# A change to a kernel

A Trainium2 kernel in Tile. Each change is traced through the code before it is run; then its result is given, and at the end why.

## The inputs

From the reference program:

~~~python
D_MODEL = 2048
BATCH = 1
SEQ = 256
DEPTH = 2
HEAD_DIM = 64
A_HEADS = 16
A_KV_HEADS = 2
A_REP = A_HEADS // A_KV_HEADS
A_WINDOW = 128
B_HEADS = 16
B_PATTERNS = ((128, 1), (512, 4), (2048, 16))
BLK = 128
NUM_BUCKETS = 32
REL_MAX_DISTANCE = 2048
N_ATTN_HEADS = A_HEADS + B_HEADS
A_WIDTH = A_HEADS * HEAD_DIM
A_KV_WIDTH = A_KV_HEADS * HEAD_DIM
B_WIDTH = B_HEADS * HEAD_DIM
EVEN_MIX = A_WIDTH + B_WIDTH
EVEN_IN = 2 * A_WIDTH + 2 * A_KV_WIDTH + 4 * B_WIDTH
C_WIDTH = 2 * D_MODEL
C_GROUPS = 16
C_GROUP_DIM = C_WIDTH // C_GROUPS
C_CHUNK = 128
C_IN = 3 * C_WIDTH
N_EVEN = (DEPTH + 1) // 2
N_ODD = DEPTH // 2
EPS = 1e-6
NEG = -1e30
SCALE = HEAD_DIM ** -0.5
kernel_name = 'hybrid_swa_dilated_sgu_trunk'
_first_inputs = setup_inputs
_drawn_inputs = setup_inputs
def setup_inputs(seed: int = 0) -> dict:
    key = jax.random.key(seed)
    ks = jax.random.split(key, 14)
    f32 = jnp.float32
    nrm = lambda k, shape, sc: jax.random.normal(k, shape, f32) * sc
    return {
        'x': nrm(ks[0], (BATCH, SEQ, D_MODEL), 1.0),
        'ev_ln_g': 1.0 + nrm(ks[1], (N_EVEN, D_MODEL), 0.01),
        'ev_w_in': nrm(ks[2], (N_EVEN, D_MODEL, EVEN_IN), D_MODEL ** -0.5),
        'ev_qk_g': 1.0 + nrm(ks[3], (N_EVEN, 4, HEAD_DIM), 0.01),
        'ev_sinks': nrm(ks[4], (N_EVEN, A_HEADS), 1.0),
        'ev_w_out': nrm(ks[5], (N_EVEN, EVEN_MIX, D_MODEL), EVEN_MIX ** -0.5),
        'od_ln_g': 1.0 + nrm(ks[6], (N_ODD, D_MODEL), 0.01),
        'od_w_in': nrm(ks[7], (N_ODD, D_MODEL, C_IN), D_MODEL ** -0.5),
        'od_v_g': 1.0 + nrm(ks[8], (N_ODD, C_WIDTH), 0.01),
        'od_w_s': nrm(ks[9], (N_ODD, C_GROUPS, C_CHUNK, C_CHUNK), C_CHUNK ** -0.5),
        'od_b_s': 1.0 + nrm(ks[10], (N_ODD, C_GROUPS, C_CHUNK), 0.01),
        'od_w_out': nrm(ks[11], (N_ODD, C_WIDTH, D_MODEL), C_WIDTH ** -0.5),
        'rel_bias': nrm(ks[12], (NUM_BUCKETS, N_ATTN_HEADS), 0.2),
    }
def setup_inputs(seed=0):
    import zlib
    import numpy as np
    out = dict(_first_inputs(seed))
    spreads = {}
    factors = {'ev_ln_g': 8.0,
     'ev_qk_g': 8.0,
     'ev_sinks': 7.087,
     'od_ln_g': 8.0,
     'od_v_g': 8.0,
     'od_b_s': 8.0}
    for name, (base, spread) in spreads.items():
        noise = np.random.default_rng([zlib.crc32(name.encode()), seed]).standard_normal(out[name].shape)
        drawn = base * np.exp(spread * noise) if base else spread * noise
        out[name] = __import__('jax').numpy.asarray(drawn.astype(out[name].dtype))
    for name, factor in factors.items():
        out[name] = (out[name] * factor).astype(out[name].dtype)
    return out
def setup_inputs(seed=0):
    import zlib
    import numpy as np
    out = dict(_drawn_inputs(seed))
    spreads = {}
    factors = {'ev_sinks': 4.726, 'od_ln_g': 3.608, 'od_v_g': 8.0, 'od_b_s': 7.08}
    for name, (base, spread) in spreads.items():
        noise = np.random.default_rng([zlib.crc32(name.encode()), seed]).standard_normal(out[name].shape)
        drawn = base * np.exp(spread * noise) if base else spread * noise
        out[name] = __import__('jax').numpy.asarray(drawn.astype(out[name].dtype))
    for name, factor in factors.items():
        out[name] = (out[name] * factor).astype(out[name].dtype)
    return out
~~~

## The kernel

This version passes the check below.

~~~python
from contextlib import ExitStack
import numpy as np
import concourse.bass as bass
import concourse.tile as tile
from concourse import mybir
from concourse._compat import with_exitstack
from concourse.masks import make_identity
F32 = mybir.dt.float32
F32R = mybir.dt.float32r
I32 = mybir.dt.int32
AF = mybir.ActivationFunctionType
ALU = mybir.AluOpType
AX = mybir.AxisListType
P = 128
S = 256
D = 2048
KT = D // P
DH = 64
EVEN_IN = 6400
CW = 4096
EPS = 1e-6
NEG = -1e30
SCALE = DH ** -0.5
NBUCKET = 32
MAXD = 2048
L1, L2, WAIT0, WQ, X0, XW = 3, 5, 20, 2, 4, 8
@with_exitstack
def trunk(ctx, tc, x, xT, ev_g, w_in0, w_kva, qk_g, sinks, w_out0, od_g, w_in1, v_g, w_sT, b_s,
          w_out1, bias, badd, tri, out):
    nc = tc.nc
    cons = ctx.enter_context(tc.tile_pool(name="cons", bufs=1))
    wpool = ctx.enter_context(tc.tile_pool(name="wpool", bufs=4))
    big = ctx.enter_context(tc.tile_pool(name="big", bufs=31))
    mid = ctx.enter_context(tc.tile_pool(name="mid", bufs=9))
    dram = ctx.enter_context(tc.tile_pool(name="dram", bufs=1, space=bass.MemoryType.DRAM))
    tiny = ctx.enter_context(tc.tile_pool(name="tiny", bufs=4))
    ps = ctx.enter_context(tc.tile_pool(name="ps", bufs=1, space=bass.MemoryType.PSUM))
    def c4(shape, name, dt=F32):
        return big.tile(shape, dt, tag="c4", name=name)
    def m2(shape, name):
        return mid.tile(shape, F32, tag="m2", name=name)
    uid = [0]
    def nm(s):
        uid[0] += 1
        return f"{s}{uid[0]}"
    banks = {"g": [0, 1, 2, 3], "s": [4, 5], "t": [6], "u": [7], "x": [5, 6], "m": [7],
             "p1": [0], "p5": [1], "p7": [2], "p6": [3], "p3": [4], "p2": [0], "p4": [3], "z": [1, 2, 4, 7]}
    turn = {}
    def psum(tag, bufs=1):
        n = turn[tag] = turn.get(tag, -1) + 1
        b = banks[tag][n % len(banks[tag])]
        return ps.tile([P, 512], F32, tag=f"b{b}", name=nm(tag))
    def rsqrt(xin, n, scale):
        a = tiny.tile([P, n], F32, tag=f"ra{n}", name=nm("ra"))
        nc.vector.tensor_scalar(a, xin, scale, EPS, op0=ALU.mult, op1=ALU.add)
        y = tiny.tile([P, n], F32, tag=f"ry{n}", name=nm("ry"))
        nc.vector.tensor_scalar(y.bitcast(I32), a.bitcast(I32), -0.5, float(0x5F3759DF),
                                op0=ALU.mult, op1=ALU.add)
        t = tiny.tile([P, n], F32, tag=f"rt{n}", name=nm("rt"))
        for _ in range(3):
            nc.vector.tensor_tensor(t, y, y, op=ALU.mult)
            nc.vector.scalar_tensor_tensor(t, t, -0.5, a, op0=ALU.mult, op1=ALU.mult)
            nc.vector.scalar_tensor_tensor(y, t, 1.5, y, op0=ALU.add, op1=ALU.mult)
        return y
    def wtile(w, kt, cw, fine=False):
        raw = wpool.tile([P, 2, 512], F32, tag="wraw", bufs=6, name=nm("wraw"))
        src = w[kt // 2].rearrange("p (k n) -> p k n", k=2)
        step = 1 if fine else 2
        for j in range(0, 2, step):
            nc.sync.dma_start(raw[:, j:j + step, :cw], src[:, j:j + step, :])
        hi = wpool.tile([P, 2, 512], F32R, tag="whi", name=nm("whi"))
        lo = wpool.tile([P, 2, 512], F32R, tag="wlo", name=nm("wlo"))
        for j in range(0, 2, step):
            js = slice(j, j + step)
            nc.scalar.copy(hi[:, js, :cw], raw[:, js, :cw])
            nc.vector.tensor_tensor(lo[:, js, :cw], raw[:, js, :cw], hi[:, js, :cw].bitcast(F32),
                                    op=ALU.subtract)
        return hi, lo
    def split(raw):
        hi = wpool.tile([P, 2, 512], F32R, tag="whi", name=nm("whi"))
        lo = wpool.tile([P, 2, 512], F32R, tag="wlo", name=nm("wlo"))
        nc.scalar.copy(hi, raw)
        nc.vector.tensor_tensor(lo, raw, hi.bitcast(F32), op=ALU.subtract)
        return hi, lo
    fillers = []
    def fill():
        while fillers:
            try:
                next(fillers[0])
                return
            except StopIteration:
                fillers.pop(0)
    def gemm(aT, nkt, w, cw, pre=None, last=None):
        tag = "z" if last else "g"
        acc = [(psum(tag), 0, 0, cw), (psum(tag), 1, 0, cw)]
        ends = {0: nkt - 1, 1: nkt - 3 if last else nkt - 1}
        for k0 in range(0, nkt, 2):
            if pre is not None:
                pre(k0)
            fine = pre is not None and k0 == 0
            whi, wlo = wtile(w, k0, cw, fine)
            if last and k0 == nkt - 2:
                last(acc.pop()[0])
                h = cw // 2
                acc += [(psum(tag), 1, 0, h), (psum(tag), 1, h, cw)]
            work = [(g, k) for g in acc for k in range(2)]
            if fine:
                work.sort(key=lambda t: t[1])
            for n, ((bank, tt, a, b), k) in enumerate(work):
                kt = k0 + k
                ah, al = aT(kt)
                sl = slice(tt * P, (tt + 1) * P)
                st, en = kt == 0, kt in (nkt - 1, ends[tt])
                if b - a < cw:
                    st = k == 0
                o = bank[:, :b - a]
                nc.tensor.matmul(o, ah[:, sl], whi[:, k, a:b], start=st, stop=False)
                nc.tensor.matmul(o, ah[:, sl], wlo[:, k, a:b], start=False, stop=False)
                nc.tensor.matmul(o, al[:, sl], whi[:, k, a:b], start=False, stop=en)
                if n % 2:
                    fill()
        return acc if last else [g[0] for g in acc]
    def quarter(aT, tt, odd):
        def get(j):
            h, l = aT(2 * j + odd)
            return h[:, tt * P:(tt + 1) * P], l[:, tt * P:(tt + 1) * P]
        return get
    def form(sT, f):
        def get(j):
            h, l = sT(j // 2)
            return h[:, f, j % 2, :], l[:, f, j % 2, :]
        return get
    def quarter_tile(w, c, k, b, name, pool=True):
        t = (c4([P, 2, 512], nm(name)) if pool else
             wpool.tile([P, 2, 512], F32, tag="wraw", bufs=6, name=nm(name)))
        eng = nc.gpsimd if pool else nc.sync
        eng.dma_start(t, w[c][b:b + 2, :, k * 512:(k + 1) * 512].rearrange("j p n -> p j n"))
        return t
    def product(bank, a, parts, s, start, stop):
        hi, lo = parts
        for r in range(2):
            ah, al = a(2 * s + r)
            nc.tensor.matmul(bank, ah, hi[:, r, :], start=start and r == 0, stop=False)
            nc.tensor.matmul(bank, ah, lo[:, r, :], start=False, stop=False)
            nc.tensor.matmul(bank, al, hi[:, r, :], start=False, stop=stop and r == 1)
        fill()
    def tiles(aT, singles):
        for w, c, kt0, nkt, take in singles:
            acc = [psum("x"), psum("x")]
            for k0 in range(kt0, kt0 + nkt, 2):
                whi, wlo = wtile(w[c], k0, 512)
                for tt in range(2):
                    for k in range(2):
                        ah, al = aT(k0 + k)
                        sl = slice(tt * P, (tt + 1) * P)
                        st, en = k0 + k == kt0, k0 + k == kt0 + nkt - 1
                        nc.tensor.matmul(acc[tt], ah[:, sl], whi[:, k, :], start=st, stop=False)
                        nc.tensor.matmul(acc[tt], ah[:, sl], wlo[:, k, :], start=False, stop=False)
                        nc.tensor.matmul(acc[tt], al[:, sl], whi[:, k, :], start=False, stop=en)
                    fill()
                last = k0 + 2 == kt0 + nkt
                if last:
                    take(c, acc)
                yield last
    def pair_first(aT, sT, w, c0, c1, blk, box):
        a = {"p1": quarter(aT, 0, 0), "p5": form(sT, 0), "p3": form(sT, 3), "p6": form(sT, 1),
             "p7": form(sT, 2)}
        bank = {}
        add = lambda o, i: nc.vector.tensor_tensor(o, o, i, op=ALU.add)
        def load(s):
            b = blk + 2 * s
            return (quarter_tile(w, c0, 0, b, "b11"), quarter_tile(w, c1, 0, b, "b12"),
                    quarter_tile(w, c1, 1, b, "b22"))
        nxt = load(0)
        yield
        for s in range(4):
            b11, b12, b22 = nxt
            box["t2"].append(b11)
            for p in ("p1", "p5", "p3", "p6", "p7"):
                if s == 0:
                    bank[p] = psum(p)
                if p == "p5":
                    add(b11, b12)
                elif p == "p6":
                    add(b11, b22)
                elif p == "p7":
                    add(b12, b22)
                raw = b22 if p == "p3" else b12 if p == "p7" else b11
                product(bank[p], a[p], split(raw), s, s == 0, s == 3)
                if s < 3 and p == "p3":
                    nxt = load(s + 1)
                if s == 3 and p == "p6":
                    p1, u2 = (m2([P, 512], nm(k)) for k in ("p1", "u2"))
                    nc.scalar.copy(p1, bank["p1"])
                    nc.vector.tensor_tensor(u2, p1, bank["p6"], op=ALU.subtract)
                    xs = m2([P, 512], nm("xs"))
                    nc.vector.tensor_tensor(xs, u2, bank["p5"], op=ALU.add)
                if s == 3 and p == "p7":
                    u3 = m2([P, 512], nm("u3"))
                    nc.vector.tensor_tensor(u3, u2, bank["p7"], op=ALU.add)
                    box["take_neg"](c1, (xs, xs), (bank["p3"], bank["p7"]))
                    box["sums"] = (p1, u3)
                yield
    def pair_rest(aT, w, c0, blk, box):
        a2, a4 = quarter(aT, 0, 1), quarter(aT, 1, 1)
        p2, p4 = psum("p2"), psum("p4")
        for s in range(4):
            t2 = box["t2"][s]
            b21 = quarter_tile(w, c0, 1, blk + 2 * s, "b21", False)
            product(p2, a2, split(b21), s, s == 0, s == 3)
            yield
            nc.vector.tensor_tensor(t2, t2, b21, op=ALU.add)
            product(p4, a4, split(t2), s, s == 0, s == 3)
            if s == 3:
                box["take2"](c0, box["sums"], (p2, p4))
            yield
    def mix(products, n, singles, m):
        done, hold = 0, 0
        for i in range(n):
            next(products)
            hold -= 1
            while done < (i + 1) * (m - 2) // n and hold <= 0:
                done += 1
                if next(singles):
                    hold = 2
        while done < m:
            done += 1
            next(singles)
    def pair_beside(aT, sT, w, c0, c1, kt0, singles, lead, n1, n2, take_neg, take2):
        box = {"t2": [], "take_neg": take_neg, "take2": take2}
        ch = tiles(aT, singles)
        at = lambda kt: aT(kt0 + kt)
        first = pair_first(at, sT, w, c0, c1, kt0 // 2, box)
        for i in range(lead):
            if i == 2:
                next(first)
            next(ch)
        mix(first, 20, ch, n1)
        mix(pair_rest(at, w, c0, kt0 // 2, box), 8, ch, n2)
        assert next(ch, None) is None
    wz = cons.tile([P, P], F32, name="wz")
    nc.vector.memset(wz, 0.0)
    wa = cons.tile([P, 1], F32, name="wa")
    nc.scalar.activation(wa, wz[:, 0:1], AF.Copy)
    warm = psum("t", 1)
    for _ in range(11):
        nc.tensor.matmul(warm[:, 0:P], wz, wz, start=True, stop=True)
    g0 = cons.tile([P, KT], F32, name="g0")
    nc.scalar.dma_start(g0, ev_g)
    ident = cons.tile([P, P], F32, name="ident")
    make_identity(nc, ident)
    hT = [None] * 4
    xTt = [None] * 4
    def load_hT(kt):
        q, r = divmod(kt, 4)
        if r == 0:
            hT[q] = (c4([P, 4, S], nm("hTh"), F32R), c4([P, 4, S], nm("hTl"), F32R))
            xTt[q] = c4([P, 4, S], nm("xT"))
        raw = xTt[q]
        nc.sync.dma_start(raw[:, r:r + 2, :],
                          xT[kt // 2].rearrange("p (k t) -> p k t", k=2))
        hi, lo = hT[q]
        for j in range(r, r + 2):
            gk = g0[:, 4 * q + j:4 * q + j + 1]
            nc.scalar.activation(hi[:, j, :], raw[:, j, :], AF.Copy, scale=gk)
            nc.vector.scalar_tensor_tensor(lo[:, j, :], raw[:, j, :], gk, hi[:, j, :].bitcast(F32),
                                           op0=ALU.mult, op1=ALU.subtract)
    def hTk(kt):
        hi, lo = hT[kt // 4]
        return hi[:, kt % 4, :], lo[:, kt % 4, :]
    ss0 = cons.tile([P, 2, 4], F32, name="ss0")
    def row_squares(tt, j):
        xp = xps.pop(0)
        nc.scalar.activation(xp, xp, AF.Square, accum_out=ss0[:, tt, j:j + 1])
    xps = []
    def load_x(tt):
        for j in range(4):
            xps.append(m2([P, 512], nm("xp")))
            nc.sync.dma_start(xps[-1], x[tt * P:(tt + 1) * P, j * 512:(j + 1) * 512])
    def row_rstd(ss, n, name):
        s2 = cons.tile([P, 2], F32, name=name + "s")
        nc.vector.tensor_reduce(s2, ss, axis=AX.X, op=ALU.add)
        r = rsqrt(s2, 2, 1.0 / n)
        keep = cons.tile([P, 2], F32, name=name)
        nc.vector.tensor_copy(keep, r)
        return keep
    def evac(acc, cw, func=AF.Copy, name="z", rs=None):
        z = c4([P, 2, 512], nm(name))
        for tt in range(2):
            nc.scalar.activation(z[:, tt, :cw], acc[tt][:, :cw], func, scale=rs[:, tt:tt + 1])
        return z
    def headnorm(z, nh):
        sq = c4([P, 2, 512], nm("sq"))
        w = nh * DH
        nc.gpsimd.tensor_tensor(sq[:, :, :w], z[:, :, :w], z[:, :, :w], op=ALU.mult)
        s = tiny.tile([P, 2 * nh], F32, tag=f"hs{nh}", name=nm("hs"))
        nc.vector.tensor_reduce(s.rearrange("p (t h) -> p t h", t=2),
                                sq[:, :, :w].rearrange("p t (h d) -> p t h d", d=DH),
                                axis=AX.X, op=ALU.add)
        r = rsqrt(s, 2 * nh, 1.0 / DH)
        return r
    def scaled(z, r, nh):
        w = nh * DH
        nc.gpsimd.tensor_tensor(
            z[:, :, :w].rearrange("p t (h d) -> p t h d", d=DH),
            z[:, :, :w].rearrange("p t (h d) -> p t h d", d=DH),
            r.rearrange("p (t h) -> p t h", t=2).unsqueeze(3).broadcast_to([P, 2, nh, DH]),
            op=ALU.mult)
    def pair_T(z, p0, n):
        tp = psum("t", 1)
        for j in range(n):
            for tt in range(2):
                nc.tensor.transpose(tp[:, j * 256 + tt * P:j * 256 + (tt + 1) * P],
                                    z[:, tt, (p0 + j) * P:(p0 + j + 1) * P], ident)
        return tp[:, :n * 256].rearrange("p (a t) -> p a t", a=n)
    def q_T(z, scale, box):
        q0 = c4([P, 4, P], nm("q0"))
        q1 = c4([P, 2, 4, P], nm("q1"), F32R)
        box.extend((q0, q1))
        for p0 in range(0, 4, 2):
            tp = pair_T(z, p0, 2)
            ps_ = slice(p0, p0 + 2)
            nc.scalar.activation(q1[:, 0, ps_, :], tp[:, :, P:2 * P], AF.Copy, scale=scale)
            nc.vector.scalar_tensor_tensor(q1[:, 1, ps_, :], tp[:, :, P:2 * P], scale,
                                           q1[:, 0, ps_, :].bitcast(F32),
                                           op0=ALU.mult, op1=ALU.subtract)
            nc.scalar.activation(q0[:, ps_, :], tp[:, :, 0:P], AF.Copy, scale=scale)
            yield
            yield
    def k_T(z, npair, box):
        k0 = c4([P, npair, P], nm("k0"))
        kh = c4([P, npair, S], nm("kh"), F32R)
        kl = c4([P, npair, S], nm("kl"), F32R)
        box.extend((k0, kh, kl))
        for p0 in range(0, npair, 2):
            tp = pair_T(z, p0, 2)
            ps_ = slice(p0, p0 + 2)
            nc.scalar.copy(kh[:, ps_, :], tp)
            nc.vector.tensor_tensor(kl[:, ps_, :], tp, kh[:, ps_, :].bitcast(F32), op=ALU.subtract)
            nc.scalar.copy(k0[:, ps_, :], tp[:, :, 0:P])
            yield
            yield
    def qk_norm(z):
        scaled(z, headnorm(z, 8), 8)
        return z
    def ka_norm(z):
        r = headnorm(z, 2)
        dup = c4([P, 2, 256], nm("kdup"))
        for j in range(2):
            nc.gpsimd.tensor_tensor(
                dup[:, :, j * 128:(j + 1) * 128].rearrange("p t (c d) -> p t c d", c=2),
                z[:, :, j * DH:(j + 1) * DH].unsqueeze(2).broadcast_to([P, 2, 2, DH]),
                r.rearrange("p (t h) -> p t h", t=2)[:, :, j:j + 1].unsqueeze(3)
                .broadcast_to([P, 2, 2, DH]),
                op=ALU.mult)
        return dup
    def bias_tile(mix, h):
        bt = c4([P, 4, 256], nm("bias"))
        nc.scalar.copy(bt, ba[:, mix:mix + 1, :].broadcast_to([P, 4, 256]))
        nc.gpsimd.dma_start(bt, bias[(mix * 16 + h) // 4].rearrange("p (h k) -> p h k", h=4),
                            accum_op=ALU.add)
        return bt
    def attention(mix, h0, first_bias, qTb, kTb, vfn, ydst):
        (q0, q1), (k0, kh, kl) = qTb, kTb
        bts = [first_bias, None]
        st = {}
        grp = {}
        def scores(i0):
            if i0 % 4 == 0:
                nmx = tiny.tile([P, 4, 2], F32, tag="nmx", name=nm("nmx"))
                mx = tiny.tile([P, 4, 2], F32, tag="mx", name=nm("mx"))
                l = tiny.tile([P, 4, 2], F32, tag="l", name=nm("l"))
                grp[i0 // 4] = (bts[i0 // 4], mx, nmx, l)
            bt, mx, nmx, l = grp[i0 // 4]
            pq = i0 // 2
            kp = (h0 + i0) // 8 if mix == 0 else pq
            sps = [psum("s", 2), psum("s", 2)]
            halves = [slice(0, 64), slice(64, 128)]
            for qpart, kpart, st_, en_ in ((0, kh, True, False), (0, kl, False, False),
                                           (1, kh, False, True)):
                for sp, half in zip(sps, halves):
                    nc.tensor.matmul(sp[:, 0:256], q1[half, qpart, pq, :], kpart[half, kp, :],
                                     start=st_, stop=en_)
            for sp, half in zip(sps, halves):
                nc.tensor.matmul(sp[:, 256:384], q0[half, pq, :], k0[half, kp, :],
                                 start=True, stop=True)
            for i, sp in zip((i0, i0 + 1), sps):
                h = h0 + i
                j = i % 4
                sb = m2([P, 384], nm("sb"))
                nc.vector.tensor_tensor_reduce(out=sb[:, 0:256], in0=sp[:, 0:256],
                                               in1=bt[:, j, :],
                                               scale=1.0, scalar=NEG, op0=ALU.add, op1=ALU.max,
                                               accum_out=mx[:, j, 1:2])
                nc.vector.tensor_tensor_reduce(out=sb[:, 256:384], in0=sp[:, 256:384],
                                               in1=bt[:, j, P:2 * P],
                                               scale=1.0, scalar=NEG, op0=ALU.add, op1=ALU.max,
                                               accum_out=mx[:, j, 0:1])
                if mix == 0:
                    nc.vector.tensor_scalar(nmx[:, j, :], mx[:, j, :], snk[:, h:h + 1], -1.0,
                                            op0=ALU.max, op1=ALU.mult)
                else:
                    nc.vector.tensor_scalar(nmx[:, j, :], mx[:, j, :], -1.0, None, op0=ALU.mult)
                pr = m2([P, 384], nm("pr"))
                nc.scalar.activation(pr[:, 0:256], sb[:, 0:256], AF.Exp, bias=nmx[:, j, 1:2],
                                     accum_out=l[:, j, 1:2])
                nc.scalar.activation(pr[:, 256:384], sb[:, 256:384], AF.Exp,
                                     bias=nmx[:, j, 0:1], accum_out=l[:, j, 0:1])
                st[i] = pr
        def ptrans(i):
            pr = st[i]
            tp = psum("t", 1)
            for b in range(3):
                nc.tensor.transpose(tp[:, b * P:(b + 1) * P], pr[:, b * P:(b + 1) * P], ident)
            pt = m2([P, 384], nm("pt"))
            nc.scalar.copy(pt, tp[:, 0:384])
            st[i] = pt
        ub = {}
        def pv(i):
            pt = st.pop(i)
            if i % 4 == 0:
                ub[0] = psum("u", 1)
            up = ub[0].rearrange("p (t h d) -> p t h d", t=2, d=DH)
            j = i % 4
            v0, v1 = vfn(i)
            nc.tensor.matmul(up[:, 0, j, :], pt[:, 256:384], v0, start=True, stop=True)
            nc.tensor.matmul(up[:, 1, j, :], pt[:, 0:128], v0, start=True, stop=False)
            nc.tensor.matmul(up[:, 1, j, :], pt[:, 128:256], v1, start=False, stop=True)
            if j == 3:
                _, mx, nmx, l = grp[i // 4]
                if mix == 0:
                    es = tiny.tile([P, 4, 2], F32, tag="es", name=nm("es"))
                    hh = h0 + i - 3
                    nc.vector.tensor_tensor(es, nmx,
                                            snk[:, hh:hh + 4].unsqueeze(2).broadcast_to([P, 4, 2]),
                                            op=ALU.add)
                    nc.scalar.activation(es, es, AF.Exp)
                    nc.vector.tensor_tensor(l, l, es, op=ALU.add)
                r = tiny.tile([P, 4, 2], F32, tag="rl", name=nm("rl"))
                nc.vector.reciprocal(r, l)
                yv = ydst.rearrange("p t (h d) -> p t h d", d=DH)[:, :, i - 3:i + 1, :]
                nc.vector.tensor_tensor(yv, up,
                                        r.rearrange("p h t -> p t h").unsqueeze(3)
                                        .broadcast_to([P, 2, 4, DH]), op=ALU.mult)
        for i in range(0, 8 + L2 + 1, 2):
            if i < 8:
                scores(i)
                if i == 0:
                    bts[1] = bias_tile(mix, h0 + 4)
            yield
            for k in (i, i + 1):
                if L1 <= k < 8 + L1:
                    ptrans(k - L1)
                if L2 <= k < 8 + L2:
                    pv(k - L2)
            yield
    def split_T(y, yT, q, tags):
        hi, lo = c4([P, 4, S], nm("yTh"), F32R), c4([P, 4, S], nm("yTl"), F32R)
        for p0 in range(0, 4, 2):
            tp = psum(*tags[(p0 // 2) % len(tags)])
            for j in range(2):
                for tt in range(2):
                    nc.tensor.transpose(tp[:, j * 256 + tt * P:j * 256 + (tt + 1) * P],
                                        y[:, tt, (p0 + j) * P:(p0 + j + 1) * P], ident)
            hs = hi[:, p0:p0 + 2, :].rearrange("p a t -> p (a t)")
            ls = lo[:, p0:p0 + 2, :].rearrange("p a t -> p (a t)")
            nc.scalar.copy(hs, tp)
            nc.vector.tensor_tensor(ls, tp, hs.bitcast(F32), op=ALU.subtract)
            if p0:
                yT[q] = (hi, lo)
            yield
            if len(tags) == 1:
                yield
    QA, GA, QB, KB, VB, GB = 0, 2, 4, 6, 8, 10
    yT0 = [None] * 4
    def gate_y(q, y, gate):
        nc.gpsimd.tensor_tensor(y, y, gate, op=ALU.mult)
        for _ in range(3):
            yield
        yield from split_T(y, yT0, q, [("t", 1)])
    in0 = lambda c, pre=None: gemm(hTk, KT, w_in0[c], 512, pre)
    acc = in0(QA, load_hT)
    box = []
    def first_evac():
        for _ in range(X0):
            yield
        for tt in range(2):
            load_x(tt)
            for _ in range(XW):
                yield
            for j in range(4):
                row_squares(tt, j)
                yield
        rs = row_rstd(ss0, D, "rstd0")
        box.append(rs)
        box.append(evac(acc, 512, rs=rs, name="qa"))
    fillers.append(first_evac())
    accq = in0(QA + 1)
    while len(box) < 2:
        fill()
    rs, zq = box
    zq1 = evac(accq, 512, rs=rs, name="qa")
    qk_norm(zq)
    acc1 = gemm(hTk, KT, w_kva, 256)
    qkg = cons.tile([P, 4], F32, name="qkg")
    nc.scalar.dma_start(qkg, qk_g)
    snk = cons.tile([P, 16], F32, name="snk")
    nc.scalar.dma_start(snk, sinks)
    ba = cons.tile([P, 2, 256], F32, name="ba")
    nc.scalar.dma_start(ba, badd.rearrange("m p k -> p m k"))
    gain = cons.tile([P, 2], F32, name="gain")
    for m in range(2):
        nc.vector.scalar_tensor_tensor(gain[:, m:m + 1], qkg[:, 2 * m:2 * m + 1], SCALE,
                                       qkg[:, 2 * m + 1:2 * m + 2], op0=ALU.mult, op1=ALU.mult)
    zkv = evac(acc1, 256, rs=rs, name="kva")
    dup = ka_norm(zkv)
    qk_norm(zq1)
    kTa = []
    ya = [None, None]
    yb = [None, None]
    def va(g):
        return lambda i: (zkv[:, 0, 128 + g * DH:128 + (g + 1) * DH],
                          zkv[:, 1, 128 + g * DH:128 + (g + 1) * DH])
    def attn_a(g, z):
        bt = bias_tile(0, 8 * g)
        if g == 0:
            for _ in range(WAIT0):
                yield
            yield from k_T(dup, 2, kTa)
        qTb = []
        yield from q_T(z, gain[:, 0:1], qTb)
        ya[g] = c4([P, 2, 512], nm("ya"))
        for _ in range(WQ):
            yield
        yield from attention(0, 8 * g, bt, qTb, kTa, va(g), ya[g])
    def attn_b(g, zq, zk, zv):
        bt = bias_tile(1, 8 * g)
        qTb, kTb = [], []
        yield from k_T(zk, 4, kTb)
        yield from q_T(zq, gain[:, 1:2], qTb)
        yb[g] = c4([P, 2, 512], nm("yb"))
        def vf(i):
            return zv[:, 0, i * DH:(i + 1) * DH], zv[:, 1, i * DH:(i + 1) * DH]
        for _ in range(WQ):
            yield
        yield from attention(1, 8 * g, bt, qTb, kTb, vf, yb[g])
    def gates(mix, g):
        base = GB if mix else GA
        gt = evac(in0(base + g), 512, AF.Silu, rs=rs, name="gt")
        def later():
            yield from gate_y(2 * mix + g, (yb if mix else ya)[g], gt)
        fillers.append(later())
    fillers.append(attn_a(0, zq))
    fillers.append(attn_a(1, zq1))
    gates(0, 0)
    gates(0, 1)
    for g in range(2):
        z = []
        for base in (KB, QB, VB):
            z.append(evac(in0(base + g), 512, rs=rs, name="zb"))
            if base != VB:
                qk_norm(z[-1])
        fillers.append(attn_b(g, z[1], z[0], z[2]))
    gates(1, 0)
    gates(1, 1)
    g1 = cons.tile([P, KT], F32, name="g1")
    nc.scalar.dma_start(g1, od_g)
    hT1 = [None] * 4
    ss1 = cons.tile([P, 2, 4], F32, name="ss1")
    def yTk(yT):
        def get(kt):
            while yT[kt // 4] is None:
                fill()
            return yT[kt // 4][0][:, kt % 4, :], yT[kt // 4][1][:, kt % 4, :]
        return get
    xq = [None] * 4
    xd = [[dram.tile([P, 512], F32, name=f"xd{q}{tt}") for tt in range(2)] for q in range(4)]
    def load_res(q):
        xq[q] = c4([P, 2, 512], nm("xq"))
        nc.gpsimd.dma_start(xq[q], x[:, q * 512:(q + 1) * 512].rearrange("(t p) n -> p t n", t=2))
    def resid(q, acc):
        for tt in range(2):
            xs = xq[q][:, tt, :]
            nc.vector.tensor_tensor(xs, acc[tt], xs, op=ALU.add)
            junk = m2([P, 512], nm("junk"))
            nc.scalar.activation(junk, xs, AF.Square, accum_out=ss1[:, tt, q:q + 1])
            nc.gpsimd.dma_start(xd[q][tt], xs)
    def res(q, tt):
        r = m2([P, 512], nm("res"))
        nc.gpsimd.dma_start(r, xd[q][tt])
        return r
    sT1 = [None] * 4
    def next_hT(q):
        hf = c4([P, 4, S], nm("hf"))
        for p0 in range(0, 4, 2):
            tp = psum("m")
            for j in range(2):
                for tt in range(2):
                    c = (p0 + j) * P
                    nc.tensor.transpose(tp[:, j * 256 + tt * P:j * 256 + (tt + 1) * P],
                                        xq[q][:, tt, c:c + P], ident)
            for j in range(2):
                kt = 4 * q + p0 + j
                nc.scalar.activation(hf[:, p0 + j, :], tp[:, j * 256:(j + 1) * 256], AF.Copy,
                                     scale=g1[:, kt:kt + 1])
            yield
        hi, lo = c4([P, 4, S], nm("hTh"), F32R), c4([P, 4, S], nm("hTl"), F32R)
        nc.scalar.copy(hi, hf)
        nc.vector.tensor_tensor(lo, hf, hi.bitcast(F32), op=ALU.subtract)
        hT1[q] = (hi, lo)
        yield
        sT1[q] = sums(hf)
    def sums(hf):
        e = hf.rearrange("p (j k) (t n) -> p j k t n", k=2, t=2)
        a11, a12, a21, a22 = (e[:, :, k, t, :] for t in range(2) for k in range(2))
        sf = c4([P, 4, 2, P], nm("sf"))
        tt = nc.vector.tensor_tensor
        tt(sf[:, 0], a22, a21, op=ALU.subtract)
        tt(sf[:, 1], sf[:, 0], a11, op=ALU.add)
        tt(sf[:, 2], a11, a21, op=ALU.subtract)
        tt(sf[:, 3], sf[:, 1], a12, op=ALU.subtract)
        sh, sl = c4([P, 4, 2, P], nm("sh"), F32R), c4([P, 4, 2, P], nm("sl"), F32R)
        nc.scalar.copy(sh, sf)
        nc.vector.tensor_tensor(sl, sf, sh.bitcast(F32), op=ALU.subtract)
        return sh, sl
    def sTk(sT):
        def get(q):
            while sT[q] is None:
                fill()
            return sT[q]
        return get
    load_res(0)
    for q in range(4):
        if q < 3:
            load_res(q + 1)
        acc = gemm(yTk(yT0), KT, w_out0[q], 512)
        resid(q, acc)
        fillers.append(next_hT(q))
    rs1 = row_rstd(ss1, D, "rstd1")
    trit = cons.tile([P, P], F32, name="trit")
    nc.scalar.dma_start(trit, tri)
    bst = cons.tile([P, 16], F32, name="bst")
    nc.scalar.dma_start(bst, b_s)
    nrs1 = cons.tile([P, 2], F32, name="nrs1")
    nc.vector.tensor_scalar(nrs1, rs1, -1.0, None, op0=ALU.mult)
    in1 = lambda c: gemm(yTk(hT1), KT, w_in1[c], 512)
    ssv = cons.tile([P, 2, 8], F32, name="ssv")
    vt = [None] * 8
    def have_v(c, v):
        c -= 8
        for tt in range(2):
            junk = m2([P, 512], nm("junk"))
            nc.scalar.activation(junk, v[:, tt, :], AF.Square, accum_out=ssv[:, tt, c:c + 1])
        gv = m2([P, 512], nm("gv"))
        nc.gpsimd.dma_start(gv, v_g[:, c * 512:(c + 1) * 512])
        nc.gpsimd.tensor_tensor(v, v, gv.unsqueeze(1).broadcast_to([P, 2, 512]), op=ALU.mult)
        vt[c] = v
    def take(c, acc):
        have_v(c, evac(acc, 512, AF.Gelu, rs=rs1, name="v"))
    def take_sums(c, ap, bank, scale):
        v = c4([P, 2, 512], nm("v"))
        for tt in range(2):
            nc.vector.tensor_tensor(v[:, tt, :], ap[tt], bank[tt], op=ALU.add)
            nc.scalar.activation(v[:, tt, :], v[:, tt, :], AF.Gelu, scale=scale[:, tt:tt + 1])
        have_v(c, v)
    take_neg = lambda *t: take_sums(*t, nrs1)
    take2 = lambda *t: take_sums(*t, rs1)
    pair_beside(yTk(hT1), sTk(sT1), w_in1, 8, 9, 0,
                [(w_in1, c, 0, KT, take) for c in (10, 11, 12, 13, 14)], 10, 20, 10, take_neg, take2)
    take(15, in1(15))
    ws = []
    for j in range(2):
        t = c4([P, 8, P], nm("ws"))
        nc.gpsimd.dma_start(t, w_sT[j].rearrange("s (g t) -> s g t", g=8))
        nc.gpsimd.tensor_tensor(t, t, trit.unsqueeze(1).broadcast_to([P, 8, P]), op=ALU.mult)
        wsh, wsl = c4([P, 8, P], nm("wsh"), F32R), c4([P, 8, P], nm("wsl"), F32R)
        nc.scalar.copy(wsh, t)
        nc.vector.tensor_tensor(wsl, t, wsh.bitcast(F32), op=ALU.subtract)
        ws.append((wsh, wsl))
    rsv = row_rstd(ssv, CW, "rstdv")
    yT1 = [None] * 8
    def sgu(c, u, gate):
        y = c4([P, 2, 512], nm("y"))
        vh, vl = c4([P, 2, 512], nm("vh"), F32R), c4([P, 2, 512], nm("vl"), F32R)
        for n in range(2):
            nc.scalar.activation(vh[:, n, :], vt[c][:, n, :], AF.Copy, scale=rsv[:, n:n + 1])
            nc.vector.scalar_tensor_tensor(vl[:, n, :], vt[c][:, n, :], rsv[:, n:n + 1],
                                           vh[:, n, :].bitcast(F32),
                                           op0=ALU.mult, op1=ALU.subtract)
        wsh, wsl = ws[c // 4]
        yield
        for gi in range(2):
            sp = psum("s", 2)
            o = sp.rearrange("p (n c) -> p n c", n=2)
            cs = slice(gi * 256, (gi + 1) * 256)
            g = (2 * c + gi) % 8
            nc.tensor.matmul(o, wsh[:, g, :], vh[:, :, cs], start=True, stop=False)
            nc.tensor.matmul(o, wsh[:, g, :], vl[:, :, cs], start=False, stop=False)
            nc.tensor.matmul(o, wsl[:, g, :], vh[:, :, cs], start=False, stop=True)
            nc.vector.scalar_tensor_tensor(y[:, :, cs], o, bst[:, 2 * c + gi:2 * c + gi + 1],
                                           u[:, :, cs], op0=ALU.add, op1=ALU.mult)
            yield
        while gate[0] is None:
            yield
        yield
        nc.gpsimd.tensor_tensor(y, y, gate[0], op=ALU.mult)
        yield
        yield
        yield from split_T(y, yT1, c, [("t", 1), ("u", 1)])
    for c in range(8):
        u = evac(in1(c), 512, AF.Gelu, rs=rs1, name="u")
        box = [None]
        fillers.append(sgu(c, u, box))
        acc = in1(16 + c)
        box[0] = evac(acc, 512, AF.Silu, rs=rs1, name="gt")
    def store(q, tt, a, b, o):
        nc.sync.dma_start(out[tt * P:(tt + 1) * P, q * 512 + a:q * 512 + b], o[:, :b - a])
    def put(q, acc):
        for tt in range(2):
            o = res(q, tt)
            nc.vector.tensor_tensor(o, acc[tt], o, op=ALU.add)
            store(q, tt, 0, 512, o)
    def whole(q, get, nkt, w, rs_):
        def most(bank):
            nc.vector.tensor_tensor(rs_[1], bank, rs_[1], op=ALU.add)
        for bank, tt, a, b in gemm(get, nkt, w, 512, last=most):
            o = m2([P, 512], nm("o"))
            nc.vector.tensor_tensor(o[:, :b - a], bank[:, :b - a], rs_[tt][:, a:b], op=ALU.add)
            store(q, tt, a, b, o)
    for q in range(3):
        put(q, gemm(yTk(yT1), 32, w_out1[q], 512))
    whole(3, yTk(yT1), 32, w_out1[3], [res(3, tt) for tt in range(2)])
def _bucket(dist):
    n = np.maximum(dist, 0)
    half = NBUCKET // 2
    large = half + (np.log(np.maximum(n, 1) / half) / np.log(MAXD / half) * (NBUCKET - half)).astype(np.int32)
    return np.where(n < half, n, np.minimum(large, NBUCKET - 1)).astype(np.int32)
def _tiles(w, cw):
    k, n = w.shape
    t = w.reshape(k // 256, 2, P, n // cw, cw).transpose(3, 0, 2, 1, 4)
    return np.ascontiguousarray(t).reshape(n // cw, k // 256, P, 2 * cw)
def _layout(x, ev_ln_g, ev_w_in, ev_qk_g, ev_sinks, ev_w_out, od_ln_g, od_w_in, od_v_g, od_w_s,
            od_b_s, od_w_out, rel_bias):
    c = np.ascontiguousarray
    x2 = np.asarray(x)[0]
    d = P + np.arange(P)[:, None] - np.arange(2 * P)[None, :]
    cnt = ((d >= 0) & (d <= 128)).astype(np.int64) + ((d >= 0) & (d % 4 == 0)) + ((d >= 0) & (d % 16 == 0))
    badd = np.full((2, P, 2 * P), NEG, np.float32)
    badd[0][(d >= 0) & (d <= 127)] = 0.0
    badd[1][cnt > 0] = np.log(cnt[cnt > 0]).astype(np.float32)
    s = np.arange(P)
    tri = (s[:, None] <= s[None, :]).astype(np.float32)
    qk = np.asarray(ev_qk_g)[0]
    w0 = np.asarray(ev_w_in)[0]
    bias = np.asarray(rel_bias).T[:, _bucket(d)]
    w_sT = np.asarray(od_w_s)[0].transpose(2, 0, 1)
    return {
        "x": c(x2),
        "xT": _tiles(x2.T, S)[0],
        "ev_g": c(np.asarray(ev_ln_g)[0].reshape(KT, P).T),
        "w_in0": _tiles(np.concatenate([w0[:, :1024], w0[:, 1280:]], axis=1), 512),
        "w_kva": _tiles(w0[:, 1024:1280], 256)[0],
        "qk_g": c(np.concatenate([qk, qk], axis=1).T),
        "sinks": c(np.broadcast_to(np.asarray(ev_sinks)[0][None], (P, 16))),
        "w_out0": _tiles(np.asarray(ev_w_out)[0], 512),
        "od_g": c(np.asarray(od_ln_g)[0].reshape(KT, P).T),
        "w_in1": _tiles(np.asarray(od_w_in)[0], 512),
        "v_g": c(np.broadcast_to(np.asarray(od_v_g)[0][None], (P, CW))),
        "w_sT": c(w_sT.reshape(P, 2, 1024).transpose(1, 0, 2)),
        "b_s": c(np.asarray(od_b_s)[0].T),
        "w_out1": _tiles(np.asarray(od_w_out)[0], 512),
        "bias": c(bias.reshape(8, 4, P, 256).transpose(0, 2, 1, 3)).reshape(8, P, 1024),
        "badd": badd,
        "tri": tri,
    }
def kernel(**inputs):
    import concourse.bacc as bacc
    from concourse.bass_utils import run_bass_kernel_spmd
    nc = bacc.Bacc("TRN2", target_bir_lowering=False, num_devices=1)
    arrays, args = {}, []
    for name, a in _layout(**inputs).items():
        arrays[f"in_{name}_dram"] = a
        args.append(nc.dram_tensor(f"in_{name}_dram", a.shape, mybir.dt.from_np(a.dtype),
                                   kind="ExternalInput").ap())
    args.append(nc.dram_tensor("out_0_dram", (S, D), F32, kind="ExternalOutput").ap())
    with tile.TileContext(nc) as tc:
        trunk(tc, *args)
    r = run_bass_kernel_spmd(nc, [arrays], core_ids=[0])
    return r.results[0]["out_0_dram"].reshape(1, S, D)
~~~

## The check

Each version is built for the chip and then run in the instruction-level simulator with its race detector on. The run must end, and the outputs must be finite and agree with the reference within bounds. A version can fail by a data race, a semaphore race, a deadlock, NaN or inf, wrong values, a read of memory that it has not written, or a refusal by the build. The simulator fills memory that was never written with NaN and refuses most reads of bytes that still belong to an earlier tile. Tile gives a tile its slot at its first write; tiles of one tag take their slots in the order in which the code first writes them, while other ready work may be reordered; a deadlock over slots is found when the kernel is built. The race detector takes semaphore waits and drains, with what follows from them, as order. Queue order serves between TensorE's matmuls and transposes, except in the row-tile case below; on another engine it does not order a compute instruction's write after an earlier compute instruction's read, whatever the distance. It also counts as data races, when nothing orders them, two engines on one PSUM bank and 32-partition quadrant, reads included; two matmuls from different row tiles of one tiling mode into one bank and quadrant; and two Pool instructions in which different Q7 cores both read or both write the same 16 partitions, the cores being counted from each operand's start partition. A wait on an engine's compute instruction covers its earlier compute instructions. Most reads of SBUF or PSUM bytes last written under another tensor's name are refused, padding included.

## Change 1, to the kernel above

~~~diff
--- before.py
+++ after.py
@@ -720,6 +720,33 @@
             o = res(q, tt)
             nc.vector.tensor_tensor(o, acc[tt], o, op=ALU.add)
             store(q, tt, 0, 512, o)
+    sT2 = [None] * 4
+    xe = [[dram.tile([P, 512], F32, name=f"xe{q}{tt}") for tt in range(2)] for q in range(4)]
+    def half_sums(q):
+        while yT1[4 + q] is None:
+            yield
+        hi, lo = yT1[4 + q]
+        yf = c4([P, 4, S], nm("yf"))
+        nc.vector.tensor_tensor(yf, hi.bitcast(F32), lo.bitcast(F32), op=ALU.add)
+        yield
+        sT2[q] = sums(yf)
+        yield
+    def put_half(q, acc):
+        for tt in range(2):
+            o = res(q, tt)
+            nc.vector.tensor_tensor(o, acc[tt], o, op=ALU.add)
+            nc.gpsimd.dma_start(xe[q][tt], o)
+    def half_res(q, tt):
+        r = m2([P, 512], nm("half"))
+        nc.gpsimd.dma_start(r, xe[q][tt])
+        return r
+    def put_sums(q, ap, bank, op):
+        for tt in range(2):
+            r = half_res(q, tt)
+            o = m2([P, 512], nm("o"))
+            nc.vector.tensor_tensor(o, ap[tt], bank[tt], op=ALU.add)
+            nc.vector.tensor_tensor(o, r, o, op=op)
+            store(q, tt, 0, 512, o)
     def whole(q, get, nkt, w, rs_):
         def most(bank):
             nc.vector.tensor_tensor(rs_[1], bank, rs_[1], op=ALU.add)
@@ -727,9 +754,13 @@
             o = m2([P, 512], nm("o"))
             nc.vector.tensor_tensor(o[:, :b - a], bank[:, :b - a], rs_[tt][:, a:b], op=ALU.add)
             store(q, tt, a, b, o)
-    for q in range(3):
-        put(q, gemm(yTk(yT1), 32, w_out1[q], 512))
-    whole(3, yTk(yT1), 32, w_out1[3], [res(3, tt) for tt in range(2)])
+    for q in range(4):
+        fillers.append(half_sums(q))
+    pair_beside(yTk(yT1), sTk(sT2), w_out1, 0, 1, KT,
+                [(w_out1, 2, 0, 32, put)] + [(w_out1, q, 0, KT, put_half) for q in (1, 0, 3)],
+                10, 20, 10, lambda *t: put_sums(*t, ALU.subtract), lambda *t: put_sums(*t, ALU.add))
+    whole(3, lambda kt: yTk(yT1)(KT + kt), KT, w_out1[3][KT // 2:],
+          [half_res(3, tt) for tt in range(2)])
 def _bucket(dist):
     n = np.maximum(dist, 0)
     half = NBUCKET // 2
~~~

### Trace

1. The diff, hunk by hunk.
 - `sT2`, `xe`: a list of four, and eight DRAM tiles [128, 512].
 - `half_sums(q)`: a filler that waits for `yT1[4 + q]`, rebuilds a float32 tile `yf` (tag c4) and calls `sums`.
 - `put_half`: residual plus first-half product, sent to `xe[q][tt]` from GpSimd.
 - `half_res`, `put_sums`: read `xe`, combine two PSUM or SBUF operands, store to `out`.
 - The tail: `for q in range(3): put(...)` on banks `g` = 0..3 goes. `pair_beside` on `w_out1` comes, with `p*` on banks 0..4 and `tiles` on `"x": [5, 6]`. `whole(3)` now has 16 k-tiles.

2. Step counts of `pair_beside`. `tiles` yields once per `k0` pair: column 2 with 32 k-tiles gives 16, and columns 1, 0, 3 give 8 each, 40 in all. `lead` 10 + `n1` 20 + `n2` 10 = 40, so `assert next(ch, None) is None` holds.

3. Is `xe[1]` written before `put_sums(1)` reads it? Column 1's `put_half` runs on step 24. `take_neg` runs at trip i=19 of the first `mix`; after i=18 the bound is 19*18//20 = 17, so 27 steps are traced. For `xe[0]`, written on step 32, `take2` comes at i=7 of the second mix, with 30 + 7*8//8 = 37 steps traced. `xe[3]` is written on step 40, before `half_res(3, tt)` is evaluated. These reads follow their writes, under the same names.

4. Weight indices. `kt0//2` = 8, so `quarter_tile` reads `w[c][b:b+2]` for b = 8, 10, 12, 14; `w_out1[c]` has 4096/256 = 16 blocks, so the last slice 14:16 is in bounds. `w_out1[3][8:]` has 8 blocks, and `wtile` indexes 0..7. `whole` with nkt=16 has `ends[1]` = 13; at k0=14 bank tt=1 is popped after kt=13, which is the stop. The slices agree.

5. Signs. In the passing use, `take_neg` scales by `nrs1`, so the quantity `xs + bank` is minus the product. Here `r - o` under `ALU.subtract` gives residual plus product. `take2` uses add. For the operands, `o = ap[tt] + bank[tt]` has `ap` in SBUF (`xs`, `p1`, `u3`) and one PSUM input, so no VectorE instruction takes two PSUM inputs, which the Trainium skill's PSUM page forbids. `hi.bitcast(F32) + lo.bitcast(F32)` reads SBUF only.

6. Space. The new PSUM tiles use existing tags, and the `dram` pool is not in SBUF. During the pair, `yT1` holds 16 c4 tiles and `sT2` 8. At s=0 the b tiles are three and three prefetched: 24 + 6 = 30 against 31; at s=2 they are three b11, one b12, one b22 and three prefetched, but `sT2[0]` and `sT2[1]` have had their last read: 16 + 4 + 8 = 28. Does the prefetch stall for ever? The current b12 and b22 release after their own products, which do not need the next load, and no load exceeds the slots.

7. Which fillers are alive when the tail starts? The last loop trip appends `sgu(7, u, box)` and then runs `in1(23)`. That gemm has 8 `k0` trips with 4 work items each and a fill on odd n, so 16 fills. `sgu(7)` takes the first three for the `vh` yield and the two `gi` yields, then sits in `while gate[0] is None: yield`. It cannot leave before `box[0] = evac(...)`, and that is traced after the gemm's last fill. The earlier `sgu(6)` needs about six fills and finishes in `in1(7)`. So exactly the tail of `sgu(7)` remains, ahead of the four `half_sums`.

8. Which PSUM does that tail need? `yield from split_T(y, yT1, c, [("t", 1), ("u", 1)])` takes `psum("t")`, which is `"t": [6]`, tag b6, then `psum("u")`, tag b7. Before the change the following gemm held only banks 0..3, so bank 6 was free. The new tail's singles use `"x": [5, 6]`.

9. The bank turn for `x`. The first `pair_beside` had five singles with two calls each, so `turn["x"]` is 9. The next calls have n=10 and n=11: 10 % 2 = 0 gives b5 for `acc[0]`, 11 % 2 = 1 gives b6 for `acc[1]`.

10. First trips of `tiles` for `(w_out1, 2, 0, 32, put)`.
 - k0=0, tt=0: six matmuls into b5; `fill()` number 1 leaves the gate loop and stops at the plain `yield`.
 - k0=0, tt=1: first write of `acc[1]`, so b6 is taken; fill 2 issues the GpSimd multiply.
 - k0=2, tt=0: fill 3 stops at the second `yield` after the multiply.
 - k0=2, tt=1: fill 4 enters `split_T` with p0=0 and traces four transposes into a new b6 tile.
 - k0=4, tt=0: fill 5 traces p0=2 in b7 and sets `yT1[7]`.
 So the new b6 tile's first write comes in the code after `acc[1]`'s, while `acc[1]` has finished only k-tiles 0..3 of 32.

11. Can the transpose tile get a slot later, when `acc[1]` is done? The tags are `bufs=1`, so its slot is released only after all of `acc[1]`'s accessors: the matmuls to kt=31 and the add in `put(2, acc)`. The matmuls at k0=28 and 30 read `aT(28)` to `aT(31)`, which are `yT1[7][0]` and `[1]`. Those tiles are `hi` and `lo` of `split_T`; `hi[:, 0:2, :]` is written by `nc.scalar.copy(hs, tp)` from exactly the p0=0 transpose tile.

12. Does reordering of ready work open the ring? The chain is: transpose into b6 waits for the release of `acc[1]`; that release waits for the matmul of kt=28; that matmul waits for the copy of `hi`; the copy waits for the transpose. Each link is a slot or data dependency, none is queue order. Slots of one tag are handed out in code order, so the transpose tile cannot precede `acc[1]` either. The ring stands on every schedule.

13. Was this absent in the first `pair_beside`? There the leftover filler was `next_hT(3)`, with `psum("m")` on bank 7, disjoint from 0..6. The overlap of `t` and `x` on bank 6 was never live at once.

14. Weighing. Indices, signs, the `xe` ordering and operand legality close. The cycle on tag b6 between column 2's second accumulator and the last `sgu` transposes is certain and is met while slots are scheduled, before any value is computed. The forecast is a deadlock found at the build.

Verdict before the run: it deadlocks (chance of passing: 4 in 100).

### Result

The version deadlocked.

~~~text
DeadlockException: Deadlock detected!
Tile t1615_8033 (needed by I-8034, InstMatmult from kernel.py::463) is waiting for a slot of tag 'b6' of pool 'ps' (bufs=1); all of that tag's slots are held by x1606_7993.
Tile wraw1711_8471 (needed by I-8472, InstDMACopy from kernel.py::70) is waiting for a slot of tag 'wraw' of pool 'wpool' (bufs=6); all of that tag's slots are held by wraw1666_8264, wraw1675_8299, wraw1681_8329, wraw1687_8359, wraw1692_8387, wraw1697_8416.
If the tiles on a line above must be live at the same time, raise bufs= for their tag or give some of them another tag.
  line 817, in kernel: with tile.TileContext(nc) as tc:
~~~

## Trying a fix

Steps 10 to 12 found this ring: t1615_8033, the first `split_T` transpose tile of `sgu(7)`, waits for b6, held by x1606_7993, column 2's `acc[1]`. The full wraw ring follows from it. One repair is to trace that `split_T` before `pair_beside` takes bank 6.

~~~diff
--- before.py
+++ after.py
@@ -757,4 +757,5 @@
     for q in range(4):
         fillers.append(half_sums(q))
+    yTk(yT1)(31)
     pair_beside(yTk(yT1), sTk(sT2), w_out1, 0, 1, KT,
                 [(w_out1, 2, 0, 32, put)] + [(w_out1, q, 0, KT, put_half) for q in (1, 0, 3)],
~~~

`yTk(yT1)(31)` fills until `yT1[7]` is set, so its tiles on b6 and b7 precede the accumulators and need nothing later. The c4 count reaches 28 while the last `sums` is traced beside three b tiles. Later it peaks at 30 against 31, at s=0 beside its prefetch. Tag m2 keeps `p1` and `u3`, leaving seven slots. Rounding in the recombined products is the main remaining risk. Chance of passing: 85 in 100.

The patched version passed the check.

The run confirms that draining `sgu(7)` first cures the fault; the patched version passed the check but was not run on a chip. The `c4` prefetches built, and the values stayed within bounds. The patch traces five fills ahead of column 2's first matmuls instead of among them, and keeps the rest of the change. Splitting in the last `sgu` through bank 7 alone would be another place, untested.

## Why change 1 failed

The deciding rule comes from the stated check: a tile gets its slot at its first write, and tiles of one tag are first written in code order. With one slot, a holder opened earlier must not need data that passes through a later tile of that tag.

Before the change, the `gemm` that followed the last `sgu` used banks 0 to 3 and left bank 6 free for its transposes.

On a chip. The build stops while the instructions are being ordered, so no program exists and nothing reaches a chip.

The trace in hindsight. Steps 7 to 12 decided it and hold: 16 fills in `in1(23)`, `turn["x"]` at 9, fill 4 at k0=2, tt=1, and kt=28 as the first matmul that needs `yT1[7]`.

The message's second line, on `wraw`, was not foreseen. It needed no cure of its own: the patched version builds with that tag unchanged.

Step 6 closed a peak of 30 against 31 on `c4` by reasoning. The failing run did not test it; the patched version keeps the same loads and `sT2` tiles and builds. It also keeps the column order of step 3, so the `xe` writes and reads ran to their end there and passed, as did the signs of step 5.

To carry over. When a new block replaces the consumer after interleaved generators, list which generators are unfinished and which single-slot PSUM tags they still need. Then check whether an accumulator opened earlier on such a tag waits for the data they produce.
